# A change to a kernel

A Trainium2 kernel in Tile. Each change is traced through the code before it is run; then its result is given, and at the end why.

## The inputs

From the reference program:

~~~python
D_MODEL = 2048
BATCH = 1
SEQ = 256
DEPTH = 2
CHUNK = 64
N_META = 16
D_FF = 4 * D_MODEL
MIX_WIDTH = D_MODEL
POOL_WIDTH = MIX_WIDTH // 2
POOL_WINDOWS = (2, 4, 8, 16)
POOL_GROUP = POOL_WIDTH // len(POOL_WINDOWS)
SSM_WIDTH = MIX_WIDTH - POOL_WIDTH
SSM_GROUP_CH = 16
SSM_GROUPS = SSM_WIDTH // SSM_GROUP_CH
SSM_STATE = 64
DT_MIN = 0.001
DT_MAX = 0.1
HEAD_DIM = 128
N_HEADS = D_MODEL // HEAD_DIM
N_KV_HEADS = 4
KV_GROUP = N_HEADS // N_KV_HEADS
IDX_HEADS = 16
IDX_DIM = 64
ROPE_THETA = 500000.0
ROPE_FRAC = 4
TOPK_MAX = 256
Q_BLOCK = 128
EPS = 1e-6
N_EVEN = (DEPTH + 1) // 2
N_ODD = DEPTH // 2
Q_W = N_HEADS * HEAD_DIM
KV_W = N_KV_HEADS * HEAD_DIM
IQ_W = IDX_HEADS * IDX_DIM
C_IN_WIDTH = Q_W + 2 * KV_W + IQ_W + IDX_DIM + IDX_HEADS
kernel_name = 'hybrid_pool_s5_dsa_block'
_drawn_inputs = setup_inputs
def setup_inputs(seed: int = 0) -> dict:
    key = jax.random.key(seed)
    ks = jax.random.split(key, 24)
    f32 = jnp.float32
    def nrm(k, shape, s):
        return jax.random.normal(k, shape, f32) * s
    n_idx = jnp.arange(SSM_STATE, dtype=f32)
    return {
        'x': nrm(ks[0], (BATCH, SEQ, D_MODEL), 1.0),
        'meta': nrm(ks[1], (N_META, D_MODEL), 1.0),
        'norm_g': 1.0 + nrm(ks[2], (DEPTH, 4, D_MODEL), 0.02),
        'ab_w_in': nrm(ks[3], (N_EVEN, D_MODEL, MIX_WIDTH), D_MODEL ** -0.5),
        'pool_w': nrm(ks[4], (N_EVEN, len(POOL_WINDOWS), POOL_GROUP, POOL_GROUP), POOL_GROUP ** -0.5),
        'pool_scale': 1.0 + nrm(ks[5], (N_EVEN, POOL_WIDTH), 0.02),
        's5_lambda_re': -0.5 + nrm(ks[6], (N_EVEN, SSM_GROUPS, SSM_STATE), 0.01),
        's5_lambda_im': math.pi * n_idx + nrm(ks[7], (N_EVEN, SSM_GROUPS, SSM_STATE), 0.01),
        's5_log_dt': jax.random.uniform(ks[8], (N_EVEN, SSM_GROUPS), f32, math.log(DT_MIN), math.log(DT_MAX)),
        's5_b_re': nrm(ks[9], (N_EVEN, SSM_GROUPS, SSM_STATE, SSM_GROUP_CH), (2.0 * SSM_GROUP_CH) ** -0.5),
        's5_b_im': nrm(ks[10], (N_EVEN, SSM_GROUPS, SSM_STATE, SSM_GROUP_CH), (2.0 * SSM_GROUP_CH) ** -0.5),
        's5_c_re': nrm(ks[11], (N_EVEN, SSM_GROUPS, SSM_GROUP_CH, SSM_STATE), (2.0 * SSM_STATE) ** -0.5),
        's5_c_im': nrm(ks[12], (N_EVEN, SSM_GROUPS, SSM_GROUP_CH, SSM_STATE), (2.0 * SSM_STATE) ** -0.5),
        's5_d': nrm(ks[13], (N_EVEN, SSM_GROUPS, SSM_GROUP_CH), 1.0),
        's5_w_glu': nrm(ks[14], (N_EVEN, SSM_WIDTH, SSM_WIDTH), SSM_WIDTH ** -0.5),
        'ab_w_out': nrm(ks[15], (N_EVEN, MIX_WIDTH, D_MODEL), MIX_WIDTH ** -0.5),
        'c_w_in': nrm(ks[16], (N_ODD, D_MODEL, C_IN_WIDTH), D_MODEL ** -0.5),
        'c_w_out': nrm(ks[17], (N_ODD, Q_W, D_MODEL), Q_W ** -0.5),
        'mlp_w1': nrm(ks[18], (DEPTH, D_MODEL, D_FF), D_MODEL ** -0.5),
        'mlp_w2': nrm(ks[19], (DEPTH, D_FF, D_MODEL), D_FF ** -0.5),
    }
def setup_inputs(seed=0):
    import zlib
    import numpy as np
    out = dict(_drawn_inputs(seed))
    spreads = {}
    factors = {}
    for name, (base, spread) in spreads.items():
        noise = np.random.default_rng([zlib.crc32(name.encode()), seed]).standard_normal(out[name].shape)
        drawn = base * np.exp(spread * noise) if base else spread * noise
        out[name] = __import__('jax').numpy.asarray(drawn.astype(out[name].dtype))
    for name, factor in factors.items():
        out[name] = (out[name] * factor).astype(out[name].dtype)
    return out
~~~

## The kernel

This version passes the check below. Parts that the changes do not touch are left out, as marked.

~~~python
import math
from contextlib import ExitStack, nullcontext
import numpy as np
import concourse.bass as bass
import concourse.tile as tile
from concourse import mybir
F32 = mybir.dt.float32
F32R = mybir.dt.float32r
I32 = mybir.dt.int32
AF = mybir.ActivationFunctionType
ALU = mybir.AluOpType
AX = mybir.AxisListType.X
MULT, ADD, SUB, MAX = ALU.mult, ALU.add, ALU.subtract, ALU.max
T = 272
D = 2048
META = 16
CHUNK = 64
EPS = 1e-6
NCH = 16
WINDOWS = (2, 4, 8, 16)
L = 8
NK = T // L
NUNIT = 8
TOPK = 64
NH = 16
HD = 128
NEG = -3.0e38
MASKED = 1.0e30
MAGIC = 12582912.0
N_HALF = 684
def f32split(x, bits):
    m, e = math.frexp(x)
    return math.ldexp(math.floor(m * 2 ** bits) / 2 ** bits, e)
class Stream:
    def __init__(self, nc, tc, wall, raw, wp):
        self.nc, self.tc, self.wall, self.raw, self.wp, self.hold = nc, tc, wall, raw, wp, None
        self.plan = []
        self.last = None
        self.marks = []
    def slots(self, pool, bufs, first=True):
        x, y = [(pool, bufs)] * bufs, [(self.wp, 4)] * 4
        self.pools, self.start = x + y if first else y + x, len(self.plan)
    def mark(self, label):
        self.marks.append((label, self.last.ins.name))
    def next(self, what, size=1024, whole=False):
        nc, i = self.nc, len(self.plan)
        self.plan.append(what)
        src = self.raw.tile([128, 1024], F32, name="wraw")
        n = 256 if i == 0 else 1024
        for o in range(0, 1024, n):
            nc.sync.dma_start(out=src[:, o:o + n], in_=self.wall[i][:, o:o + n])
        if whole:
            return src
        if self.hold and i >= self.hold[0]:
            with self.tc.issue_after(self.hold[1]), self.tc.issue_after(self.hold[2]):
                return self.parts(i, src, size)
        return self.parts(i, src, size)
    def parts(self, i, src, size):
        nc = self.nc
        hl, bufs = self.pools[(i - self.start) % len(self.pools)]
        hi = hl.tile([128, 1024], F32R, name="whi", bufs=bufs)
        lo = hl.tile([128, 1024], F32R, name="wlo", bufs=bufs)
        n = 256 if i == 0 else size
        for o in range(0, size, n):
            x = slice(o, o + n)
            nc.scalar.activation(out=hi[:, x], in_=src[:, x], func=AF.Copy)
            nc.vector.tensor_tensor(out=lo[:, x], in0=src[:, x], in1=hi[:, x].bitcast(F32), op=SUB)
        return hi, lo
def build(ctx, nc, tc, A, out, dbg=None, stop=None):
    vec, act, pe, sp, pool = nc.vector, nc.scalar, nc.tensor, nc.sync, nc.gpsimd
    sq = nc.gpsimd
    dbg = dbg or (lambda name, ap: None)
    keep = ctx.enter_context(tc.tile_pool(name="keep", bufs=1))
    resid = ctx.enter_context(tc.tile_pool(name="resid", bufs=2))
    apool = ctx.enter_context(tc.tile_pool(name="apool", bufs=4))
    wr = ctx.enter_context(tc.tile_pool(name="wr", bufs=4))
    small = ctx.enter_context(tc.tile_pool(name="small", bufs=3))
    tmp = ctx.enter_context(tc.tile_pool(name="tmp", bufs=4))
    mm = ctx.enter_context(tc.tile_pool(name="mm", bufs=2, space=bass.MemoryType.PSUM))
    sd = ctx.enter_context(tc.tile_pool(name="sd", bufs=4, space=bass.MemoryType.PSUM))
    dram = ctx.enter_context(tc.tile_pool(name="dram", bufs=1, space=bass.MemoryType.DRAM))
    wp = ctx.enter_context(tc.tile_pool(name="wp", bufs=4))
    st = Stream(nc, tc, A["wall"], wr, wp)
    ones = keep.tile([128, 128], F32, name="ones")
    vec.memset(ones, 1.0)
    eps = keep.tile([128, 1], F32, name="eps")
    vec.memset(eps, EPS)
    act.activation(out=eps, in_=eps, func=AF.Copy)
    g_t = keep.tile([128, 2, 4, NCH], F32, name="g_t")
    act.dma_start(out=g_t, in_=A["gT"])
    h = [resid.tile([128, 8, T], F32, name="h") for _ in range(2)]
    def load_h(c, n=4, queue=sp):
        queue.dma_start(out=h[c // 8][:, c % 8:c % 8 + n, :], in_=A["hT"][:, c:c + n, :])
# ... lines 94 to 96 left out
    ident = keep.tile([128, 128], F32, name="ident")
    spare = keep.tile([128, 1], F32, name="spare")
    vec.memset(spare, 1.0)
    def hx(c, t0=0):
        return h[c // 8][:, c % 8, t0:]
    def hx2(c, k, t0=0):
        return h[c // 8][:, c % 8:c % 8 + k, t0:]
    def pt2():
        return mm.tile([128, 2, 512], F32, name="mm")
    def ps1():
        return sd.tile([128, 512], F32, name="sd")
    def busy(o, k, after=None):
        with tc.high_priority(600):
            for _ in range(k):
                with tc.issue_after(after) if after else nullcontext():
                    after = pe.matmul(out=o[:, 384:512], lhsT=ones, rhs=ones, start=True, stop=True, skip_group_check=True).ins
    class Pair:
        def __init__(self, wide):
            self.t = [pt2()] if wide else [ps1(), ps1()]
        def m(self, i):
            return self.t[0][:, i, :] if len(self.t) == 1 else self.t[i]
        def spans(self, n, o=0):
            if len(self.t) == 1:
                return [(0, 2, self.t[0][:, :, o:o + n])]
            return [(i, 1, x[:, None, o:o + n]) for i, x in enumerate(self.t)]
    def tt(out, in0, in1, op):
        return vec.tensor_tensor(out=out, in0=in0, in1=in1, op=op)
    def soon():
        return tc.high_priority(600)
    def stt(out, in0, scalar, in1, op0, op1):
        return vec.scalar_tensor_tensor(out=out, in0=in0, scalar=scalar, in1=in1, op0=op0, op1=op1)
    def tsc(out, in0, s1, s2, op0, op1=None):
        if op1 is None:
            vec.tensor_scalar(out=out, in0=in0, scalar1=s1, scalar2=None, op0=op0)
        else:
            vec.tensor_scalar(out=out, in0=in0, scalar1=s1, scalar2=s2, op0=op0, op1=op1)
    def copy(out, in_, scale=1.0):
        return act.activation(out=out, in_=in_, func=AF.Copy, scale=scale)
    def split(hi, lo, src):
        copy(hi, src)
        tt(lo, src, hi.bitcast(F32), SUB)
    def three(o, wh, wl, ah, al, first, last):
        pe.matmul(out=o, lhsT=wh, rhs=ah, start=first, stop=False)
        pe.matmul(out=o, lhsT=wh, rhs=al, start=False, stop=False)
        st.last = pe.matmul(out=o, lhsT=wl, rhs=ah, start=False, stop=last)
    def two(o, wh, wl, both, ah, first, last):
        pe.matmul(out=o, lhsT=wh, rhs=both, start=first, stop=False, skip_group_check=True)
        st.last = pe.matmul(out=o[:, :256], lhsT=wl, rhs=ah, start=False, stop=last, skip_group_check=True)
    def linear(name, groups, kcs, actf, n, row0=0, col0=0, before=None, mid=None, m_outer=False,
               wide=None):
        pts = [Pair(i < 2 and not m_outer) for i in range(len(groups))]
        nq = len(kcs) // 4
        def product(pt, w, q, i, m):
            s = slice(i * 256 + m * 128, i * 256 + m * 128 + 128)
            c, ends = kcs[4 * q + i], (q == 0 and i == 0, q == nq - 1 and i == 3)
            if wide:
                two(pt.m(m), w[0][:, s], w[1][:, s], wide(c), actf(c)[0], *ends)
            else:
                three(pt.m(m)[:, :n], w[0][:, s], w[1][:, s], *actf(c), *ends)
        for q in range(nq):
            if before:
                before(q)
            for pt, g in zip(pts, groups):
                w = st.next((name, row0 + q * 512, 4, col0 + g * 256, 256))
                if mid and pt is pts[0]:
                    mid(q)
                for i, m in [(i, m) for m in range(2) for i in range(4)] if m_outer and q == nq - 1 else \
                        [(i, m) for i in range(4) for m in range(2)]:
                    product(pt, w, q, i, m)
        return pts
    class Sums:
        def __init__(self, n, late=2):
            self.n, self.late, self.squares = n, late, []
            self.acc = small.tile([128, T], F32, name="sqacc", bufs=2)
        def add(self, c, src):
            n = self.n
            if c == 0:
                act.activation(out=self.acc[:, :n], in_=src, func=AF.Square)
                return
            sq = tmp.tile([128, T], F32, name="sq", tag="t1", bufs=4)
            act.activation(out=sq[:, :n], in_=src, func=AF.Square)
            if c < NCH - self.late:
                tt(self.acc[:, :n], self.acc[:, :n], sq[:, :n], ADD)
            else:
                self.squares.append(sq)
        def totals(self, w, t0=0, runs=4, ps=None):
            ps = ps or ps1()
            parts = [self.acc] + self.squares
            for j, x in enumerate(parts):
                for i in range(runs):
                    self.end = pe.matmul(out=ps[:w, i:i + 1], lhsT=x[:, t0 + i * w:t0 + i * w + w], rhs=ones[:, 0:1],
                                         start=j == 0 and i == 0, stop=j == len(parts) - 1, skip_group_check=True)
            return ps
    def rstd_from(ps, w, n=4):
        v, s, r, t = (small.tile([128, 4], F32, name=x)[:w, :n] for x in ("nv", "ns", "nr", "nt"))
        act.activation(out=s, in_=ps[:w, :n], func=AF.Sqrt, bias=eps[:w], scale=1.0 / D)
        tsc(v, ps[:w, :n], 1.0 / D, EPS, MULT, ADD)
        vec.reciprocal(out=v, in_=v)
        tt(r, s, v, MULT)
        stt(t, s, -0.5, r, MULT, MULT)
        stt(r, t, 1.5, r, ADD, MULT)
        return r
    def root_table(last):
        with tc.issue_after(last.ins):
            act.activation(out=spare, in_=spare, func=AF.Sqrt)
    def bcast(r, w, ps=None):
        ps = ps or ps1()
        dg = tmp.tile([128, T], F32, name="dg", tag="t1", bufs=4)[:w, :4 * w]
        tt(dg.rearrange("p (i q) -> p i q", i=4), ident[:w, None, :w].to_broadcast([w, 4, w]),
           r[:, :, None].to_broadcast([w, 4, w]), MULT)
        bcast.last = pe.matmul(out=ps[:, :4 * w], lhsT=ones[:w, :], rhs=dg, start=True, stop=True, skip_group_check=True)
        return ps[:, :4 * w]
    def keep_bcast(r, w, ps=None):
        o = small.tile([128, T], F32, name="rb", bufs=2)
        copy(o[:, :4 * w], bcast(r, w, ps))
        return o
    def act_tiles():
        hi = [apool.tile([128, 8, T], F32R, name="a") for _ in range(2)]
        lo = [apool.tile([128, 8, T], F32R, name="a") for _ in range(2)]
        return hi, lo
    def side_by_side():
        x = [apool.tile([128, 8, T], F32R, name="a").rearrange("p (c s) t -> p c s t", s=2) for _ in range(4)]
        return [[y[:, :, s, :] for y in x] for s in range(2)] + [x]
    def chunk(hl, s, c, t0=0, n=None):
        k = 16 // len(hl[s])
        return hl[s][c // k][:, c % k, t0:t0 + (n or T - t0)]
    def acts(hl, t0=0, n=None):
        return lambda c: (chunk(hl, 0, c, t0, n), chunk(hl, 1, c, t0, n))
    def normed_split(layer, i, c, hl, t0=0):
        hi, lo = chunk(hl, 0, c, t0), chunk(hl, 1, c, t0)
        g = g_t[:, layer, i, c:c + 1]
        x = copy(hi, hx(c, t0), scale=g)
        stt(lo, hx(c, t0), g, hi.bitcast(F32), MULT, SUB)
        return x
    def residual(layer, i, mix, sums, t0, after):
        n = T - t0
        bt = ps1()
        ps = sums.totals(n // 4)
# ... lines 235 to 239 left out
        kept = small.tile([128, T], F32, name="rb", bufs=2)[:, :n]
        d = []
        def quarter(q):
            for c in (0, 1, 2) if q == 0 else (4 * q, 4 * q + 2):
# ... lines 244 to 247 left out
                t = tmp.tile([128, 2, T], F32, name="rt", tag="t2", bufs=4)[:, :k, :n]
# ... lines 249 to 256 left out
    def mlp(layer, a, t0, hpool, quarter):
        n = T - t0
        aget = acts(a, t0, n)
        wide = (lambda c: a[2][c // 4][:, c % 4, :, t0:]) if len(a) == 3 else None
        r = []
        sums = Sums(n, 0)
        facc = [resid.tile([128, 8, T], F32, name="acc") for _ in range(2)]
        def fx(c, k):
            return facc[c // 8][:, c % 8:c % 8 + k, :n]
        osums = Sums(n)
        w1, w2 = f"w1_{layer}", f"w2_{layer}"
        def squares(q):
            quarter(q)
            for c in range(max(0, 4 * q - 4), 4 * q):
                sums.add(c, hx(c, t0))
        def last_squares(q):
            if q == 3:
                for c in range(12, 16):
                    sums.add(c, hx(c, t0))
        def taken(g, pt, force=False):
            o = {}
            for (m, k, x), (_, _, y) in zip(pt.spans(n), pt.spans(n, 256 if wide else 0)):
                if force or wide:
                    o[g, m] = tmp.tile([128, 2, T], F32, name="rl", tag="t2", bufs=4)[:, :k, :n]
                    copy(o[g, m], y if wide else x)
                    if wide:
                        tt(o[g, m], o[g, m], x, ADD)
            return o
        def out1(g, pt, raws, fh, fl):
            raws = raws or taken(g, pt)
            for m, k, x in pt.spans(n):
                c = 2 * g + m
                rb = r[0][:, None, :n].to_broadcast([128, k, n])
                rl = raws[g, m] if raws else tmp.tile([128, 2, T], F32, name="rl", tag="t2", bufs=4)[:, :k, :n]
                stt(rl, rl if raws else x, 0.0, rb, MAX, MULT)
                act.activation(out=rl, in_=rl, func=AF.Square)
                split(fh[c // 8][:, c % 8:c % 8 + k, :n], fl[c // 8][:, c % 8:c % 8 + k, :n], rl)
        for b in range(4):
            fh = [hpool.tile([128, 8, T], F32R, name="f") for _ in range(2)]
            fl = [hpool.tile([128, 8, T], F32R, name="f") for _ in range(2)]
# ... lines 297 to 305 left out
                def spread(q):
                    if q == 2:
                        with tc.high_priority(250), tc.issue_after(st.last.ins):
                            r.append(keep_bcast(root, n // 4, ps))
                        for g, pt in zip(gs, pts):
                            out1(g, pt, raws, fh, fl)
# ... lines 312 to 337 left out
        return fx, osums
    def by_tokens(get, pts, name, row, col, qs, t_outer=False):
        ws = [st.next((name, row + 256 * q, 2, col, 512)) for q in qs]
        order = [(j, i, t) for j in range(len(qs)) for i in range(2) for t in range(2)]
        for j, i, t in sorted(order, key=lambda x: x[2]) if t_outer else order:
            (hi, lo), c = ws[j], 2 * qs[j] + i
            ah, al = get(c)
            s, w = slice(128 * t, 128 * t + 128), slice(512 * i, 512 * i + 512)
            three(pts[t], ah[:, s], al[:, s], hi[:, w], lo[:, w], c == 0, c == NCH - 1)
    def tail(b, fget, facc):
        f = [x.rearrange("p c t -> p (c t)")[:, :D] for x in facc]
        if b == 3:
            ht = [apool.tile([128, 8, T], F32, name="a").rearrange("p c t -> p (c t)")[:, :D] for _ in range(2)]
            gb = apool.tile([128, 8, T], F32, name="a").rearrange("p c t -> p (c t)")[:, :D]
# ... lines 352 to 358 left out
        ss = small.tile([128, 2, 4], F32, name="ss", bufs=1)
        for g in range(4):
# ... lines 361 to 368 left out
            for t in range(2):
# ... lines 370 to 374 left out
                if b == 3:
                    sq = tmp.tile([128, 2 * T], F32, name="sq", tag="t2", bufs=4)[:, :512]
                    act.activation(out=sq, in_=x, func=AF.Square, accum_out=ss[:, t, g:g + 1])
                    fg = tmp.tile([128, 2 * T], F32, name="fg", tag="t2", bufs=4)[:, :512] if end else x
# ... lines 379 to 387 left out
    def mixer0(mx):
        a = act_tiles()
        aget = acts(a)
        kd = dram.tile([NUNIT, 128, 15 * 16], F32, name="kd")
        qd = dram.tile([NUNIT, 128, 1024], F32, name="qd")
        lam = mx.tile([128, 3, 32], F32, name="lam")
        Uf = mx.tile([128, 64 * NK + 32], F32, name="U")
        Sf = mx.tile([128, 64 * NK + 32], F32, name="S")
        U, S = (x[:, :64 * NK].rearrange("p (x k) -> p x k", k=NK) for x in (Uf, Sf))
        for x in (Uf, Sf):
            pool.memset(x[:, 64 * NK:], 0.0)
        un = resid.tile([128, 8, T], F32, name="acc")
        w = T // 4
        tags = {"q": 2, "w": 1, "p": 2, "m1": 2, "qq": 2, "ut": 2}
        same = {"qq": "m1", "qr": "q", "yt": "ut", "pwa": "q", "pwb": "w"}
        def st_tile(name):
            tag = same.get(name, name)
            return mx.tile([128, 4 * T if tag == "p" else 1024], F32, name=name, tag=tag, bufs=tags[tag])[:, :1024]
        sums0 = Sums(T, 0)
        def squares(q):
            for c in range(4 * q, 4 * q + 4):
                sums0.add(c, hx(c))
        def prepare(q):
            if q == 0:
                act.dma_start(out=lam, in_=A["lam"])
                sq.dma_start(out=ident, in_=A["ident"])
            for c in range(4 * q, 4 * q + 4):
                normed_split(0, 0, c, a)
            if q:
                squares(q - 1)
        def ahead(q):
            if q < 3:
                load_h(4 * q + 4)
        def u_out(gs, pts):
            for g, pt in zip(gs, pts):
                for m, k, x in pt.spans(T):
                    tt(un[:, 2 * g + m:2 * g + m + k, :], x, rb[:, None, :].to_broadcast([128, k, T]), MULT)
# ... lines 425 to 444 left out
        pw = ssm_powers(mx, lam, st_tile)
        tz = []
        def toeplitz():
            p = len(tz)
            t = resid.tile([128, 8 * T], F32, name="tz", tag="h")[:, :2048].rearrange("p (u g x) -> p u g x", u=2, g=8)
            src = kd[2 * p:2 * p + 2].rearrange("u (g c) x -> c (u g) x", c=16)
            for j in range(L):
                sq.dma_start(out=t[16 * j:16 * j + 16].rearrange("p u g x -> p (u g) x"),
                             in_=src[:, :, 112 - 16 * j:240 - 16 * j])
            tz.append(t)
        work = ssm_tables(mx, pw, st_tile, u_in, U, S, kd, qd, toeplitz)
        count = [0]
        def fill(q):
            if count[0] % 3 == 0:
                next(work)
            count[0] += 1
        for g in (3,):
            u_out([g], linear("ab_in", [g], range(16), aget, T, col0=1024, before=fill))
        st.mark("in_ssm")
        up = resid.tile([128, 8, T], F32, name="acc")
        rc = mx.tile([128, 4, 16], F32, name="rc")
        sq.dma_start(out=rc, in_=A["rcount"])
        psc = mx.tile([128, 8], F32, name="psc")
        sq.dma_start(out=psc, in_=A["pscale"])
        def difference(g, win):
            u = up[:, 2 * g:2 * g + 2, :]
            cur, sh = u, 1
            while sh < win:
                nxt = tmp.tile([128, 2, T], F32, name="win", tag="t2", bufs=4)
                copy(nxt[:, :, :sh], cur[:, :, :sh])
                tt(nxt[:, :, sh:], cur[:, :, sh:], cur[:, :, :T - sh], ADD)
                cur, sh = nxt, sh * 2
            tt(cur[:, :, :16], cur[:, :, :16], rc[:, g:g + 1, :].to_broadcast([128, 2, 16]), MULT)
            stt(u[:, :, 16:], cur[:, :, 16:], 1.0 / win, u[:, :, 16:], MULT, SUB)
            tt(u[:, :, :16], cur[:, :, :16], u[:, :, :16], SUB)
        for g, win in enumerate(WINDOWS):
            pt, = linear("ab_in", [g], range(16), aget, T, before=fill)
            tt(up[:, 2 * g:2 * g + 2, :], pt.t[0][:, :, :T], rb[:, None, :].to_broadcast([128, 2, T]), MULT)
            difference(g, win)
        st.mark("in_pool")
        yp = [apool.tile([128, 8, T], F32R, name="a") for _ in range(2)]
        for g in range(4):
            if g % 2 == 0:
                wp = st.next(("pool", g * 256, 4, 0, 256), whole=True)
            pt = pt2()
            for k in range(2):
                for m in range(2):
                    o = (g % 2) * 512 + k * 256 + m * 128
                    st.last = pe.matmul(out=pt[:, m, :T], lhsT=wp[:, o:o + 128], rhs=up[:, 2 * g + k, :],
                                        start=k == 0, stop=k == 1)
            for m in range(2):
                c = 2 * g + m
                copy(yp[0][:, c, :], pt[:, m, :T], scale=psc[:, c:c + 1])
                stt(yp[1][:, c, :], pt[:, m, :T], psc[:, c:c + 1], yp[0][:, c, :].bitcast(F32), MULT, SUB)
        dbg("yp_hi", yp[0].bitcast(F32))
        st.mark("pool_w")
        g2 = [mx.tile([128, 4 * T], F32, name=f"g2{i}", tag="p", bufs=2).rearrange("p (c t) -> p c t", c=4) for i in range(2)]
        gl = [apool.tile([128, 8, T], F32R, name="a") for _ in range(2)]
        mix = [resid.tile([128, 8, T], F32, name="acc") for _ in range(2)]
        yget = lambda c: (yp[0][:, c, :], yp[1][:, c, :])
        def rest():
            for _ in work:
                yield
            yield from y_out(mx, pw, st_tile, Uf, Sf, S, toeplitz, tz, qd, gl, g2, turned)
        turned = []
        outs = rest()
        for g in range(8):
            pt, = linear("ab_out", [g], range(8), yget, T, before=lambda q: next(outs, None))
            copy(mix[g // 4][:, (2 * g) % 8:(2 * g) % 8 + 2, :], pt.t[0][:, :, :T])
        for _ in outs:
            pass
        st.mark("out1")
        ys = [apool.tile([128, 8, T], F32R, name="a") for _ in range(2)]
        gget = lambda c: (gl[0][:, c, :], gl[1][:, c, :])
        for gs in ([0, 1, 2], [3]):
            with tc.issue_after(turned[0]):
                pts = linear("glu", gs, range(8), gget, T)
            for g, pt in zip(gs, pts):
                for m, k, x in pt.spans(T):
                    c = slice(2 * g + m, 2 * g + m + k)
                    w2 = tmp.tile([128, 2, T], F32, name="rl", tag="t2", bufs=4)[:, :k]
# ... lines 526 to 533 left out
        h[:] = [resid.tile([128, 8, T], F32, name="h") for _ in range(2)]
        for q in range(4):
            load_h(4 * q)
        sums = Sums(T)
# ... lines 538 to 547 left out
    def ssm_powers(mx, lam, st_tile):
        space = [st_tile("pwa"), st_tile("pwb")]
        n = [0]
        def t(dt=F32, w=32):
            if (n[0] % 1024) + w > 1024:
                n[0] += 1024 - n[0] % 1024
            x = space[n[0] // 1024][:, n[0] % 1024:n[0] % 1024 + w]
            n[0] += w
            return x.bitcast(dt) if dt != F32 else x
# ... lines 557 to 608 left out
        def floor_half(o, x):
            tsc(o, x, 0.5, -0.25, MULT, ADD)
            tsc(o, o, MAGIC, None, ADD)
            tsc(o, o, MAGIC, None, SUB)
# ... lines 613 to 639 left out
        vec.reciprocal(out=den, in_=den)
# ... lines 641 to 648 left out
        f1 = mx.tile([128, 32, 2], F32, name="f1")
        f2 = mx.tile([128, 32, 2], F32, name="f2")
# ... lines 651 to 673 left out
        ard = mx.tile([128, 32, 2, 9], F32, name="ard")
        aix = mx.tile([128, 32, 2, 9], F32, name="aix")
        for i in range(2):
            vec.tensor_copy(ard[:, :, i, :], pr)
        vec.tensor_copy(aix[:, :, 0, :], pi)
        tsc(aix[:, :, 1, :], pi, -1.0, None, MULT)
        return f1, f2, ard, aix
    def ssm_tables(mx, pw, st_tile, u_in, U, S, kd, qd, toeplitz):
        f1, f2, ard, aix = pw
        kp = [mx.tile([128, 15 * 16], F32, name=f"kp{i}") for i in range(2)]
        xb = [mx.tile([128, 8, 2, 16], F32, name=f"xb{i}") for i in range(2)]
        for i in range(2):
            pool.memset(kp[i][:, :112], 0.0)
            pool.memset(xb[i], 0.0)
        sh = [128, 8, 8, 16]
        dk = mx.tile([128, NUNIT, 16], F32, name="dk")
        sq.dma_start(out=dk, in_=A["dk"])
        vec.memset(S[:, :, 0], 0.0)
        def first(i):
            bc = mx.tile([128, 528], F32, name="bc", tag="bc", bufs=2)[:, :512].rearrange("p (x a c) -> p x a c", x=4, a=8)
# ... lines 694 to 697 left out
            x1 = mx.tile([128, 8, 16], F32, name="x1", bufs=2)
            x2 = mx.tile([128, 8, 16], F32, name="x2", bufs=2)
# ... lines 700 to 726 left out
            return x1, x2, ad, ax
        def second(i, x1, x2, ad, ax):
            p, w = st_tile("p"), st_tile("w")
            p4, w4 = (x.rearrange("p (a j c) -> p a j c", a=8, j=8) for x in (p, w))
# ... lines 731 to 734 left out
                m1 = st_tile("m1")
# ... lines 736 to 750 left out
        for i in range(NUNIT):
            x = first(i)
            yield
            u_in(i)
            second(i, *x)
            if i in (3, 5):
                toeplitz()
            yield
    def y_out(mx, pw, st_tile, Uf, Sf, S, toeplitz, tz, qd, gl, g2, turned):
        a8, x8 = pw[2][:, :, :, 8], pw[3][:, :, :, 8]
        qs = {}
        def load(i):
            qs[i] = st_tile("qr" if i % 2 else "qq")
            sq.dma_start(out=qs[i], in_=qd[i])
        def sums_of(p):
            yt = st_tile("yt")
            pc = [ps1(), ps1()]
            def at(u, g):
                return pc[g % 2][64 * u:64 * u + 64, 128 * (g // 2):128 * (g // 2) + 128]
            for g in range(8):
                for u in range(2):
                    x = NK * (16 * p + 8 * u + g)
                    pe.matmul(out=at(u, g), lhsT=Uf[:, x:x + 64], rhs=tz[p][:, u, g, :],
                              start=g < 2, stop=False, skip_group_check=True)
            for a in range(4):
                for r in range(2):
                    for g in range(2):
                        for u in range(2):
                            half = slice(64 * g, 64 * g + 64)
                            x = NK * (16 * p + 8 * u + 2 * a + r)
                            last = pe.matmul(out=at(u, 2 * a + g), lhsT=Sf[half, x:x + 64],
                                             rhs=qs[2 * p + u][half, 256 * a + 128 * r:256 * a + 128 * r + 128],
                                             start=False, stop=r == 1, skip_group_check=True)
            v = yt.rearrange("p (j g c) -> p g j c", g=8, j=L)
            for x in range(2):
                copy(v[:, x::2], pc[x].rearrange("p (a j c) -> p a j c", a=4, j=L))
            return yt, last.ins
        def turned_back(p, yt):
            n = 64 + NK
            y = tmp.tile([128, 2, T], F32, name="y", tag="t2", bufs=4)
            for x in range(2):
                pd = ps1()
                for j in range(4):
                    o = 128 * (4 * x + j)
                    last = pe.transpose(pd[:, n * j:n * j + n], yt[:n, o:o + 128], ident[:n, :n])
                for u in range(2):
                    (copy if u else vec.tensor_copy)(
                        y[:, u].rearrange("p (k j) -> p j k", j=L)[:, 4 * x:4 * x + 4, :],
                        pd[:, :4 * n].rearrange("p (j k) -> p j k", k=n)[:, :, 64 * u:64 * u + NK])
            w = tmp.tile([128, 2, T], F32, name="w", tag="t2", bufs=4)
            act.activation(out=w, in_=y, func=AF.Square)
            tsc(w, w, 0.044715, 1.0, MULT, ADD)
            tt(w, w, y, MULT)
            act.activation(out=w, in_=w, func=AF.Tanh, scale=math.sqrt(2.0 / math.pi))
            i = 2 * p
            z = g2[i // 4][:, i % 4:i % 4 + 2, :]
            stt(z, w, 1.0, y, ADD, MULT)
            copy(gl[0][:, i:i + 2, :], z, scale=0.5)
            stt(gl[1][:, i:i + 2, :], z, 0.5, gl[0][:, i:i + 2, :].bitcast(F32), MULT, SUB)
            return last.ins
        for k in range(2, NK):
            hp = S[:, :, k - 1].rearrange("p (a r) -> p a r", r=2)
            hk = S[:, :, k].rearrange("p (a r) -> p a r", r=2)
            w1 = mx.tile([128, 32, 2], F32, name="w1", bufs=2)
            w2 = mx.tile([128, 32, 2], F32, name="w2", bufs=2)
            tt(w1, a8, hp, MULT)
            tt(w2, x8, hp[:, :, ::-1], MULT)
            tt(hk, hk, w1, ADD)
            tt(hk, hk, w2, ADD)
            if k == 16:
                for i in range(4):
                    load(i)
                for _ in range(2):
                    toeplitz()
            if k % 4 == 0:
                yield
        yield
        end, yts = None, []
        for step in range(NUNIT // 2 + 1):
            with soon():
                if step < NUNIT // 2:
                    if step + 2 < NUNIT // 2:
                        load(2 * step + 4)
                        load(2 * step + 5)
                    with tc.issue_after(end) if end else nullcontext():
                        yt, end = sums_of(step)
                    yts.append(yt)
                    yield
                if step:
                    with tc.issue_after(end):
                        end = turned_back(step - 1, yts[step - 1])
                    yield
        turned.append(end)
    def mixer1(a, at, quarter):
        aget = acts(a)
        scale = HD ** -0.5
        nkeys = (META + 128, T)
        first = (0, META + 128)
        gs = [0, 1, 2]
        sums = Sums(T, 0)
        def squares(q):
            quarter(q)
            for c in range(max(0, 4 * q - 4), 4 * q):
                sums.add(c, hx(c))
        def last_squares(q):
            if q == 3:
                for c in range(12, 16):
                    sums.add(c, hx(c))
        pts = linear("c_in", gs, range(16), aget, T, col0=2048, before=squares, mid=last_squares)
        rbank, xbank = ps1(), ps1()
        with tc.high_priority(250):
            root = rstd_from(sums.totals(T // 4, ps=rbank), T // 4)
        xk = xbank[:, :T]
        def index_keys(x):
            hi, lo = st.next(("c_in", 1024 * x, 8, 4096, 80), 640)
            for i in range(8):
                ah, al = aget(8 * x + i)
                three(xk[:80, :], hi[:, 80 * i:80 * i + 80], lo[:, 80 * i:80 * i + 80], ah, al,
                      x == 0 and i == 0, x == 1 and i == 7)
        index_keys(0)
        with tc.high_priority(250), tc.issue_after(st.last.ins):
            rb = keep_bcast(root, T // 4, rbank)
        slot = resid.tile([128, 8 * T], F32, name="acc")
        K = slot[:, :4 * T].rearrange("p (h t) -> p h t", h=4)
        bias = slot[:, 4 * T:6 * T].rearrange("p (q t) -> p q t", q=2)
        KI = slot[:, 6 * T:7 * T]
        V = at.tile([128, 3, 512], F32, name="V")
        rk = at.tile([32, 4, T], F32, name="rk", tag="xs", bufs=2)
        sp.dma_start(out=rk, in_=A["rope_k"])
        rp = at.tile([128, 2, 2, 24], F32, name="rp")
        sp.dma_start(out=rp, in_=A["rope_q"])
        def kv_out(g, pt):
            for m, k, x in pt.spans(T):
                rbb = rb[:, None, :].to_broadcast([128, k, T])
                if g < 2:
                    tt(K[:, 2 * g + m:2 * g + m + k, :], x, rbb, MULT)
                    continue
                vt = tmp.tile([128, 2, T], F32, name="vt", tag="t2", bufs=4)[:, :k]
                tt(vt, x, rbb, MULT)
                for i in range(k):
                    pv = ps1()
                    for c in range(3):
                        n = min(128, T - 128 * c)
                        pe.transpose(pv[:n, 128 * c:128 * c + 128], vt[:, i, 128 * c:128 * c + n], ident)
                    o = 256 * (g - 2) + 128 * (m + i)
                    copy(V[:, 0:2, o:o + 128], pv[:, 0:256].rearrange("p (c d) -> p c d", c=2))
                    copy(V[:16, 2, o:o + 128], pv[:16, 256:384])
        for g, pt in zip(gs, pts):
            kv_out(g, pt)
        index_keys(1)
        rq = small.tile([128, 2], F32, name="rq", bufs=1)
        vec.tensor_copy(rq, rstd_from(sums.totals(128, META, 2), 128, 2))
        tt(KI[0:64], xk[0:64, :], rb[0:64], MULT)
        tt(KI[64:80], xk[64:80, :], rb[64:80], MULT)
        sw = at.tile([32, 4, T], F32, name="sw", tag="xs", bufs=2)
        vec.stream_shuffle(out=sw, in_=K[0:32], mask=[(i + 16) % 32 for i in range(32)])
        tt(sw, sw, rk[:, 1:2, :].to_broadcast([32, 4, T]), MULT)
        tt(K[0:32], K[0:32], rk[:, 0:1, :].to_broadcast([32, 4, T]), MULT)
        tt(K[0:32], K[0:32], sw, ADD)
        sk = at.tile([32, 4, T], F32, name="sk", tag="xs", bufs=2)[:, 0, :]
        vec.stream_shuffle(out=sk, in_=KI[0:32], mask=[(i + 8) % 16 if i < 16 else i for i in range(32)])
# ... lines 912 to 914 left out
        wi = small.tile([128, 2, 16], F32, name="wi", bufs=1)
        pw = ps1()
# ... lines 917 to 920 left out
        def queries(col, hd, r0, nh):
# ... lines 922 to 935 left out
            x = at.tile([128, 2, 512], F32, name="xs", tag="xs", bufs=2)
# ... lines 937 to 942 left out
            w = at.tile([128, 4, 2, nh, half], F32, name="rw", tag="rw")
# ... lines 944 to 950 left out
        QI = resid.tile([128, 8, T], F32, name="acc")
# ... lines 952 to 962 left out
        for hh in range(16):
            s = slice(64 * (hh % 2), 64 * (hh % 2) + 64)
            rl = tmp.tile([128, 2 * T], F32, name="rl", tag="t2", bufs=4)
# ... lines 966 to 977 left out
        mk = tmp.tile([128, 2, T], F32, name="mk", tag="t2", bufs=4)
        sp.dma_start(out=mk, in_=A["mask"])
        wk = tmp.tile([128, 2, T], F32, name="wk", tag="t2", bufs=4)
        for t in range(2):
# ... lines 982 to 985 left out
            for r in range(TOPK // 8):
                m8 = small.tile([128, 8], F32, name="m8", bufs=2)
# ... lines 988 to 992 left out
        ao = [at.tile([128, 2, 256], F32R, name="ao", bufs=16) for _ in range(NH)]
        qts, lgs, pts = {}, {}, {}
        def project(g):
            for x in queries(512 * g, 128, 0, 4):
                yield
            for i in range(4):
                pq = ps1()
                for t in range(2):
                    pe.transpose(pq[:, 128 * t:128 * t + 128], x[:, t, 128 * i:128 * i + 128], ident)
                qt = at.tile([128, 256], F32, name="qt", bufs=5)
                copy(qt, pq[:, :256])
                qts[4 * g + i] = qt
        def weigh(hh):
            qt, kv = qts[hh], hh // 4
            lg = tmp.tile([128, 2, T], F32, name="lg", tag="t2", bufs=4)
            sm = small.tile([128, 2, 4], F32, name="sm")
# ... lines 1009 to 1022 left out
        def turned(hh):
            lg = lgs.pop(hh)
            p0 = tmp.tile([128, 384], F32, name="p0", tag="t2", bufs=4)
            p1 = at.tile([16, 128], F32, name="p1", bufs=3)
# ... lines 1027 to 1036 left out
        def attend(hh):
            (p0, p1), kv = pts.pop(hh), hh // 4
            po = ps1()
            o = slice(128 * kv, 128 * kv + 128)
            pe.matmul(out=po[:, 0:256], lhsT=V[:, 0, o], rhs=p0[:, 0:256], start=True, stop=False)
            pe.matmul(out=po[:, 128:256], lhsT=V[:, 1, o], rhs=p0[:, 256:384], start=False, stop=False)
            pe.matmul(out=po[:, 64:128], lhsT=V[:16, 1, o], rhs=p1[:, 0:64], start=False, stop=False)
            pe.matmul(out=po[:, 192:256], lhsT=V[:16, 2, o], rhs=p1[:, 64:128], start=False, stop=True)
            hi, lo = ao[hh][:, 0], ao[hh][:, 1]
            copy(hi, po[:, :256])
            tt(lo, po[:, :256], hi.bitcast(F32), SUB)
        pt, = linear("c_in", [3], range(16), aget, T, col0=2048)
        first_queries = project(0)
        for _ in range(3):
# ... lines 1051 to 1053 left out
        for _ in first_queries:
# ... lines 1055 to 1072 left out
        mix = [resid.tile([128, 8, T], F32, name="acc") for _ in range(2)]
        sums = Sums(256)
# ... lines 1075 to 1089 left out
    def to_next(layer, i, a, t0=0):
        return lambda c: normed_split(layer, i, c, a, t0)
    def scope(name, bufs):
        return tc.tile_pool(name=name, bufs=bufs, reuse_waits="tile")
    with scope("mx", 1) as mx:
        st.slots(mx, 0)
        mix, sums = mixer0(mx)
# ... lines 1097 to 1100 left out
        f, sums = mlp(0, a, 0, hp, quarter)
# ... lines 1102 to 1105 left out
        mix, sums = mixer1(a, at, quarter)
# ... lines 1107 to 1112 left out
def pair_layout(x):
    g, n = x.shape[:2]
    r = x.reshape((g // 2, 2 * n) + x.shape[2:])
    return np.moveaxis(r, 1, 0)
# ... lines 1117 to 1145 left out
    for half in (16, 8):
# ... lines 1147 to 1168 left out
def matrices(x):
    m = {"ab_in": x["ab_w_in"][0], "ab_out": x["ab_w_out"][0], "glu": x["s5_w_glu"][0],
         "pool": x["pool_w"][0].reshape(1024, 256), "c_in": x["c_w_in"][0], "c_out": x["c_w_out"][0]}
    for i in range(2):
        m[f"w1_{i}"] = x["mlp_w1"][i]
        m[f"w2_{i}"] = x["mlp_w2"][i]
    return m
def pack(plan, x):
    m = matrices(x)
    wall = np.zeros((len(plan), 128, 1024), np.float32)
    for i, (name, row, nk, col, nc) in enumerate(plan):
        w = m[name][row:row + 128 * nk, col:col + nc].reshape(nk, 128, nc)
        wall[i, :, :nk * nc] = w.transpose(1, 0, 2).reshape(128, nk * nc)
    return wall
def kernel(**inputs):
# ... lines 1184 to 1189 left out
    A = {k: nc.dram_tensor(k, v.shape, F32, kind="ExternalInput").ap() for k, v in arrays.items()}
    A["wall"] = nc.dram_tensor("wall", (N_HALF, 128, 1024), F32, kind="ExternalInput").ap()
    out = nc.dram_tensor("out", (T - META, D), F32, kind="ExternalOutput").ap()
# ... lines 1193 to 1199 left out
~~~

## The check

Each version is built for the chip and then run in the instruction-level simulator with its race detector on. The run must end, and the outputs must be finite and agree with the reference within bounds. A version can fail by a data race, a semaphore race, a deadlock, NaN or inf, wrong values, a read of memory that it has not written, or a refusal by the build. The simulator fills memory that was never written with NaN and refuses most reads of bytes that still belong to an earlier tile. Tile gives a tile its slot at its first write; tiles of one tag take their slots in the order in which the code first writes them, while other ready work may be reordered; a deadlock over slots is found when the kernel is built.

## Change 1, to the kernel above

~~~diff
--- before.py
+++ after.py
@@ -27,7 +27,7 @@
 NEG = -3.0e38
 MASKED = 1.0e30
 MAGIC = 12582912.0
-N_HALF = 684
+N_HALF = 686
 def f32split(x, bits):
     m, e = math.frexp(x)
     return math.ldexp(math.floor(m * 2 ** bits) / 2 ** bits, e)
@@ -449,8 +449,8 @@
             t = resid.tile([128, 8 * T], F32, name="tz", tag="h")[:, :2048].rearrange("p (u g x) -> p u g x", u=2, g=8)
             src = kd[2 * p:2 * p + 2].rearrange("u (g c) x -> c (u g) x", c=16)
             for j in range(L):
-                sq.dma_start(out=t[16 * j:16 * j + 16].rearrange("p u g x -> p (u g) x"),
-                             in_=src[:, :, 112 - 16 * j:240 - 16 * j])
+                toeplitz.last = sq.dma_start(out=t[16 * j:16 * j + 16].rearrange("p u g x -> p (u g) x"),
+                                             in_=src[:, :, 112 - 16 * j:240 - 16 * j]).ins
             tz.append(t)
         work = ssm_tables(mx, pw, st_tile, u_in, U, S, kd, qd, toeplitz)
         count = [0]
@@ -477,25 +477,27 @@
             tt(cur[:, :, :16], cur[:, :, :16], rc[:, g:g + 1, :].to_broadcast([128, 2, 16]), MULT)
             stt(u[:, :, 16:], cur[:, :, 16:], 1.0 / win, u[:, :, 16:], MULT, SUB)
             tt(u[:, :, :16], cur[:, :, :16], u[:, :, :16], SUB)
-        for g, win in enumerate(WINDOWS):
-            pt, = linear("ab_in", [g], range(16), aget, T, before=fill)
-            tt(up[:, 2 * g:2 * g + 2, :], pt.t[0][:, :, :T], rb[:, None, :].to_broadcast([128, 2, T]), MULT)
-            difference(g, win)
-        st.mark("in_pool")
         yp = [apool.tile([128, 8, T], F32R, name="a") for _ in range(2)]
-        for g in range(4):
-            if g % 2 == 0:
-                wp = st.next(("pool", g * 256, 4, 0, 256), whole=True)
+        def pooled(g):
+            wp = st.next(("pool", g * 256, 2, 0, 256), whole=True)
             pt = pt2()
             for k in range(2):
                 for m in range(2):
-                    o = (g % 2) * 512 + k * 256 + m * 128
+                    o = k * 256 + m * 128
                     st.last = pe.matmul(out=pt[:, m, :T], lhsT=wp[:, o:o + 128], rhs=up[:, 2 * g + k, :],
                                         start=k == 0, stop=k == 1)
             for m in range(2):
                 c = 2 * g + m
                 copy(yp[0][:, c, :], pt[:, m, :T], scale=psc[:, c:c + 1])
                 stt(yp[1][:, c, :], pt[:, m, :T], psc[:, c:c + 1], yp[0][:, c, :].bitcast(F32), MULT, SUB)
+        for g, win in enumerate(WINDOWS):
+            pt, = linear("ab_in", [g], range(16), aget, T, before=fill)
+            tt(up[:, 2 * g:2 * g + 2, :], pt.t[0][:, :, :T], rb[:, None, :].to_broadcast([128, 2, T]), MULT)
+            difference(g, win)
+            if g:
+                with tc.issue_after(st.last.ins):
+                    pooled(g - 1)
+        st.mark("in_pool")
         dbg("yp_hi", yp[0].bitcast(F32))
         st.mark("pool_w")
         g2 = [mx.tile([128, 4 * T], F32, name=f"g2{i}", tag="p", bufs=2).rearrange("p (c t) -> p c t", c=4) for i in range(2)]
@@ -505,11 +507,17 @@
         def rest():
             for _ in work:
                 yield
-            yield from y_out(mx, pw, st_tile, Uf, Sf, S, toeplitz, tz, qd, gl, g2, turned)
-        turned = []
+            yield from y_out(mx, pw, st_tile, Uf, Sf, S, toeplitz, tz, qd, gl, g2, turned, anchor)
+        turned, anchor = [], []
         outs = rest()
+        def between(q):
+            if q == 1 and g == 0:
+                pooled(3)
+            if q == 0 and g == 7:
+                anchor.append(st.last.ins)
+            next(outs, None)
         for g in range(8):
-            pt, = linear("ab_out", [g], range(8), yget, T, before=lambda q: next(outs, None))
+            pt, = linear("ab_out", [g], range(8), yget, T, before=between)
             copy(mix[g // 4][:, (2 * g) % 8:(2 * g) % 8 + 2, :], pt.t[0][:, :, :T])
         for _ in outs:
             pass
@@ -677,9 +685,17 @@
             vec.tensor_copy(ard[:, :, i, :], pr)
         vec.tensor_copy(aix[:, :, 0, :], pi)
         tsc(aix[:, :, 1, :], pi, -1.0, None, MULT)
-        return f1, f2, ard, aix
+        steps = [(ard[:, :, :, 8], aix[:, :, :, 8])]
+        for i in range(3):
+            (r, x), (r2, x2, w) = steps[-1], (mx.tile([128, 32, 2], F32, name=f"step{i}{j}") for j in range(3))
+            tt(r2, r, r, MULT)
+            tt(w, x, x, MULT)
+            tt(r2, r2, w, SUB)
+            stt(x2, r, 2.0, x, MULT, MULT)
+            steps.append((r2, x2))
+        return f1, f2, ard, aix, steps
     def ssm_tables(mx, pw, st_tile, u_in, U, S, kd, qd, toeplitz):
-        f1, f2, ard, aix = pw
+        f1, f2, ard, aix, _ = pw
         kp = [mx.tile([128, 15 * 16], F32, name=f"kp{i}") for i in range(2)]
         xb = [mx.tile([128, 8, 2, 16], F32, name=f"xb{i}") for i in range(2)]
         for i in range(2):
@@ -756,29 +772,31 @@
             if i in (3, 5):
                 toeplitz()
             yield
-    def y_out(mx, pw, st_tile, Uf, Sf, S, toeplitz, tz, qd, gl, g2, turned):
-        a8, x8 = pw[2][:, :, :, 8], pw[3][:, :, :, 8]
+    def y_out(mx, pw, st_tile, Uf, Sf, S, toeplitz, tz, qd, gl, g2, turned, anchor):
         qs = {}
         def load(i):
             qs[i] = st_tile("qr" if i % 2 else "qq")
             sq.dma_start(out=qs[i], in_=qd[i])
-        def sums_of(p):
-            yt = st_tile("yt")
-            pc = [ps1(), ps1()]
-            def at(u, g):
-                return pc[g % 2][64 * u:64 * u + 64, 128 * (g // 2):128 * (g // 2) + 128]
+        pcs = {}
+        def at(p, u, g):
+            return pcs[p][g % 2][64 * u:64 * u + 64, 128 * (g // 2):128 * (g // 2) + 128]
+        def own(p):
+            pcs[p] = [ps1(), ps1()]
             for g in range(8):
                 for u in range(2):
                     x = NK * (16 * p + 8 * u + g)
-                    pe.matmul(out=at(u, g), lhsT=Uf[:, x:x + 64], rhs=tz[p][:, u, g, :],
-                              start=g < 2, stop=False, skip_group_check=True)
+                    last = pe.matmul(out=at(p, u, g), lhsT=Uf[:, x:x + 64], rhs=tz[p][:, u, g, :],
+                                     start=g < 2, stop=False, skip_group_check=True)
+            return last.ins
+        def carried(p):
+            yt, pc = st_tile("yt"), pcs[p]
             for a in range(4):
                 for r in range(2):
                     for g in range(2):
                         for u in range(2):
                             half = slice(64 * g, 64 * g + 64)
                             x = NK * (16 * p + 8 * u + 2 * a + r)
-                            last = pe.matmul(out=at(u, 2 * a + g), lhsT=Sf[half, x:x + 64],
+                            last = pe.matmul(out=at(p, u, 2 * a + g), lhsT=Sf[half, x:x + 64],
                                              rhs=qs[2 * p + u][half, 256 * a + 128 * r:256 * a + 128 * r + 128],
                                              start=False, stop=r == 1, skip_group_check=True)
             v = yt.rearrange("p (j g c) -> p g j c", g=8, j=L)
@@ -808,36 +826,51 @@
             copy(gl[0][:, i:i + 2, :], z, scale=0.5)
             stt(gl[1][:, i:i + 2, :], z, 0.5, gl[0][:, i:i + 2, :].bitcast(F32), MULT, SUB)
             return last.ins
-        for k in range(2, NK):
-            hp = S[:, :, k - 1].rearrange("p (a r) -> p a r", r=2)
-            hk = S[:, :, k].rearrange("p (a r) -> p a r", r=2)
-            w1 = mx.tile([128, 32, 2], F32, name="w1", bufs=2)
-            w2 = mx.tile([128, 32, 2], F32, name="w2", bufs=2)
-            tt(w1, a8, hp, MULT)
-            tt(w2, x8, hp[:, :, ::-1], MULT)
-            tt(hk, hk, w1, ADD)
-            tt(hk, hk, w2, ADD)
-            if k == 16:
-                for i in range(4):
-                    load(i)
-                for _ in range(2):
-                    toeplitz()
-            if k % 4 == 0:
-                yield
-        yield
-        end, yts = None, []
+        Sr = S.rearrange("p (a r) k -> p a r k", r=2)
+        def onward(step, to, frm):
+            r, x = step
+            n = len(range(*to.indices(NK)))
+            w1, w2 = (st_tile(y)[:, :64 * n].rearrange("p (a r k) -> p a r k", a=32, r=2) for y in ("w", "yt"))
+            shape = [128, 32, 2, n]
+            tt(w1, r[:, :, :, None].to_broadcast(shape), Sr[:, :, :, frm], MULT)
+            tt(w2, x[:, :, :, None].to_broadcast(shape), Sr[:, :, ::-1, frm], MULT)
+            tt(Sr[:, :, :, to], Sr[:, :, :, to], w1, ADD)
+            tt(Sr[:, :, :, to], Sr[:, :, :, to], w2, ADD)
+        s8, s16, s32, s64 = pw[4]
+        for i in range(4):
+            load(i)
+        for p in range(2):
+            own(p)
+            toeplitz()
+        for step, to, frm in ((s8, slice(2, 33, 2), slice(1, 32, 2)), (s16, slice(4, 33, 4), slice(2, 31, 4)),
+                              (s32, slice(8, 33, 8), slice(4, 29, 8)), (s64, slice(16, 17), slice(8, 9)),
+                              (s64, slice(24, 25), slice(16, 17)), (s64, slice(32, 33), slice(24, 25)),
+                              (s32, slice(12, 29, 8), slice(8, 25, 8)), (s16, slice(6, 31, 4), slice(4, 29, 4)),
+                              (s8, slice(3, 34, 2), slice(2, 33, 2))):
+            with soon():
+                onward(step, to, frm)
+            yield
+        while not anchor:
+            yield
+        end, yts = anchor[0], []
+        def behind():
+            return tc.issue_after(end)
         for step in range(NUNIT // 2 + 1):
             with soon():
                 if step < NUNIT // 2:
+                    if step > 1:
+                        with behind():
+                            end = own(step)
                     if step + 2 < NUNIT // 2:
-                        load(2 * step + 4)
-                        load(2 * step + 5)
-                    with tc.issue_after(end) if end else nullcontext():
-                        yt, end = sums_of(step)
+                        with tc.issue_after(toeplitz.last):
+                            load(2 * step + 4)
+                            load(2 * step + 5)
+                    with behind():
+                        yt, end = carried(step)
                     yts.append(yt)
                     yield
                 if step:
-                    with tc.issue_after(end):
+                    with behind():
                         end = turned_back(step - 1, yts[step - 1])
                     yield
         turned.append(end)
@@ -858,18 +891,17 @@
                     sums.add(c, hx(c))
         pts = linear("c_in", gs, range(16), aget, T, col0=2048, before=squares, mid=last_squares)
         rbank, xbank = ps1(), ps1()
-        with tc.high_priority(250):
-            root = rstd_from(sums.totals(T // 4, ps=rbank), T // 4)
-        xk = xbank[:, :T]
+        xk, root = xbank[:, :T], []
         def index_keys(x):
             hi, lo = st.next(("c_in", 1024 * x, 8, 4096, 80), 640)
             for i in range(8):
+                if x == 0 and i == 4:
+                    with tc.high_priority(250), tc.issue_after(st.last.ins):
+                        root.append(rstd_from(sums.totals(T // 4, ps=rbank), T // 4))
                 ah, al = aget(8 * x + i)
                 three(xk[:80, :], hi[:, 80 * i:80 * i + 80], lo[:, 80 * i:80 * i + 80], ah, al,
                       x == 0 and i == 0, x == 1 and i == 7)
         index_keys(0)
-        with tc.high_priority(250), tc.issue_after(st.last.ins):
-            rb = keep_bcast(root, T // 4, rbank)
         slot = resid.tile([128, 8 * T], F32, name="acc")
         K = slot[:, :4 * T].rearrange("p (h t) -> p h t", h=4)
         bias = slot[:, 4 * T:6 * T].rearrange("p (q t) -> p q t", q=2)
@@ -895,9 +927,11 @@
                     o = 256 * (g - 2) + 128 * (m + i)
                     copy(V[:, 0:2, o:o + 128], pv[:, 0:256].rearrange("p (c d) -> p c d", c=2))
                     copy(V[:16, 2, o:o + 128], pv[:16, 256:384])
+        index_keys(1)
+        with tc.high_priority(250), tc.issue_after(st.last.ins):
+            rb = keep_bcast(root[0], T // 4, rbank)
         for g, pt in zip(gs, pts):
             kv_out(g, pt)
-        index_keys(1)
         rq = small.tile([128, 2], F32, name="rq", bufs=1)
         vec.tensor_copy(rq, rstd_from(sums.totals(128, META, 2), 128, 2))
         tt(KI[0:64], xk[0:64, :], rb[0:64], MULT)
~~~

### Trace

1. The diff, in order.
   - `N_HALF` goes from 684 to 686.
   - `toeplitz` keeps its last DMA as `toeplitz.last`.
   - The pool product becomes `pooled(g)`. It runs inside the `ab_in` loop for g-1 and reads `up`, writes `yp` (apool tag "a") and takes one "mm" tile. `yp` is now first written inside that loop.
   - `between` replaces the lambda: `pooled(3)` at g=0, q=1, and an anchor at g=7, q=0.
   - `steps` adds nine [128,32,2] tiles to `mx`.
   - `sums_of` is split into `own` and `carried`, sharing "sd" banks through `pcs`.
   - The serial scan over S becomes nine `onward` steps using tags "w" and "ut".
   - `mixer1` moves the root into `index_keys(0)`, and moves the broadcast and `kv_out` behind `index_keys(1)`.

2. The weight count. The old code called `st.next` for "pool" at g=0 and g=2, two pieces. The new code calls it for g=0..3, four pieces. 684 + 2 = 686. A piece is `("pool", g*256, 2, 0, 256)`, so `pack` fills 2*256 = 512 columns. `o = k*256 + m*128` ends at 384+128 = 512. The index `up[:, 2*g + k, :]` is unchanged. This agrees.

3. `toeplitz.last`. The slots are tag "h", two buffers. tz0 and tz1 are made at units 3 and 5. `own(0)` reads tz0, then `toeplitz()` writes tz2; `own(1)` reads tz1, then tz3 follows. Each new tile follows the last reader of an older one in code order, so this chain has no cycle of its own.

4. The data order of `pooled`. `pooled(0)` is called after `difference(1, 4)`, and `up` chunks 0 and 1 were finished by `difference(0, 2)`. `pooled(3)` is called before the q=1 products of `ab_out` g=0. Those q=0 products read chunks 0 to 3 of `yp`, written by `pooled(0)` and `pooled(1)`. Chunks 6 and 7 come from `pooled(3)`, just before q=1 needs chunks 4 to 7. Every read is behind its write.

5. The slots of `yp`. Question: is there room for `yp` while `ab_in` still runs? `apool` has `bufs=4`, and tag "a" is shared by name. `act_tiles()` makes two `hi` and two `lo` tiles under `name="a"`, four in all, filled by `normed_split(0, 0, c, a)`. All four slots are therefore held by `a`. The `ab_in` loop reads `a` through `aget` over `range(16)` in every group. `chunk` uses k = 8, so chunks 0-7 read hi[0] and lo[0], and chunks 8-15 read hi[1] and lo[1]. The first of these to be finished, hi[0] and lo[0], have their last reads in q=1 of the g=3 product.
   In the old order `yp` was written after that whole loop. In the new order the first write is `copy(yp[0][:, c, :], pt[:, m, :T], ...)` in `pooled(0)`, after the g=1 product. That copy must therefore wait for matmuls of g=3. A wait alone is not yet a hang, so the other resource has to be counted.

6. The slots of `pt`. `linear` with one group makes `Pair(True)`, which is one `pt2()`; `pooled` also takes a `pt2()`. Tag "mm" has `bufs=2`. First writes, in code order: ab_in g0, g1, pooled(0), g2, pooled(1), g3, pooled(2).
   - g0 takes slot 0 and g1 takes slot 1. Both are emptied by the `tt` into `up`, which needs no "a" slot.
   - pooled(0) takes one slot, say 0. Its four matmuls run. Its readers are the copy and `stt` into `yp`, which wait for a slot of tag "a". Slot 0 stays held.
   - g2 takes slot 1, runs, and its `tt` into `up` frees it.
   - pooled(1) takes slot 1. Its readers write the same `yp` tiles, which still have no slot. Slot 1 stays held.
   - g3 needs a third slot. Both are held.
   
   The cycle is: `yp[0]` waits for the release of a tile of `a`; that release waits for g3's matmuls; those wait for an "mm" slot; the slots wait for the evacuations of pooled(0) and pooled(1), which write `yp`.

7. Can reordering break it? The scheduler may place weight splits ahead of the blocked ACT copy, so the weight stream is no obstacle to g2. For g3 to get through, its first write would have to come before that of pooled(1) or pooled(0). Tiles of one tag are first written in code order, so it cannot pass either. `issue_after(st.last.ins)` only pins pooled behind the preceding product on PE, and offers no way round. Could another route empty the banks? GpSimd and DMA cannot reach PSUM, as the Trainium skill's PSUM page says, and the only readers in the code are these copies and `stt`s. Do the left-out lines free `a` sooner? The printed g=2 and g=3 products read `aget` themselves, so no earlier release is possible. The cycle stands on every schedule.

8. `between`. `fill` runs 4 + 16 = 20 times and advances `work` at counts 0,3,...,18, seven times. Sixteen yields leave nine for the first calls of `outs`. Call 10 enters `y_out`, and call 15 is g=7, q=0, which fills `anchor` first. Sixteen calls give seven `onward` steps; the final drain gives the other two, and then `while not anchor` is false. The Python loop ends. `g` is mixer0's loop variable and is seen by the closure.

9. `onward`. The recurrence is S[k] += a·S[k-1] for k = 2..33 with S[0] = 0. Up-sweep: evens 2..32 with s8, then 4..32 by 4 with s16, and 8..32 by 8 with s32. The serial s64 steps complete 16 from 8, 24 from 16 and 32 from 24. Down-sweep: 12, 20, 28 from 8, 16, 24; then 6..30 from 4..28; then 3..33 from 2..32. The largest n is 16, so 64*16 = 1024 fits the temporaries. Source and destination columns are disjoint in every step. `steps` squares as r²-x² and 2rx, and the sign held in x carries through. The values are right.

10. `own` and `carried`. `own(0)` and `own(1)` hold all four "sd" banks. The products in that stretch use "mm", and `own(2)` comes in code after `carried(0)` and `carried(1)`. Step 0 runs `carried(0)`; step 1 runs `carried(1)` and then `turned_back(0)`, whose `ps1()` takes a bank that `carried(0)` has emptied. No second cycle appears here.

11. `mixer1`. The third product takes two "sd" banks, and `rbank` and `xbank` take two. `rb` is written before the first `kv_out`, and the copy in `keep_bcast` frees `rbank` before the `pv` tiles are needed. `xbank` is finished by `index_keys(1)` and read by the `KI` lines. This closes.

12. Weighing. The scan, the counts and the new reads hold. The fault is the early first write of `yp`: four "a" slots held by `a` until the g=3 product, and two "mm" slots held by pooled(0) and pooled(1) until `yp` has a slot. It depends on no timing and is met while slots are being allotted, before any value is computed. The forecast is a deadlock over slots, reported at build.

Verdict before the run: it deadlocks (chance of passing: 4 in 100).

### Result

The version deadlocked.

~~~text
DeadlockException: Deadlock detected!
Tile a_987 (needed by I-1343, InstActivation from kernel.py::134) is waiting for a slot of tag 'a' (without tag= or offset=, a tile's tag is its name) of pool 'apool' (bufs=4); all of that tag's slots are held by a_102, a_103, a_104, a_105.
Tile whi_1834 (needed by I-1836, InstActivation from kernel.py::66) is waiting for a slot of tag 'whi' (without tag= or offset=, a tile's tag is its name) of pool 'wp' (bufs=4); all of that tag's slots are held by whi_1583, whi_1613, whi_1672, whi_1702.
Tile mm_1580 (needed by I-1587, InstMatmult from kernel.py::139) is waiting for a slot of tag 'mm' (without tag= or offset=, a tile's tag is its name) of pool 'mm' (bufs=2); all of that tag's slots are held by mm_1338, mm_1571.
Tile wraw_1993 (needed by I-1994, InstDMACopy from kernel.py::51) is waiting for a slot of tag 'wraw' (without tag= or offset=, a tile's tag is its name) of pool 'wr' (bufs=4); all of that tag's slots are held by wraw_1746, wraw_1832, wraw_1862, wraw_1902.
Tile h_3364 (needed by I-3366, InstDMACopy from kernel.py::93) is waiting for a slot of tag 'h' (without tag= or offset=, a tile's tag is its name) of pool 'resid' (bufs=2); all of that tag's slots are held by tz_2508, tz_2535.
Tile qq_2815 (needed by I-2816, InstDMACopy from kernel.py::779) is waiting for a slot of tag 'm1' of pool 'mx' (bufs=2); all of that tag's slots are held by qq_2482, qq_2486.
Tile qr_2817 (needed by I-2818, InstDMACopy from kernel.py::779) is waiting for a slot of tag 'q' of pool 'mx' (bufs=2); all of that tag's slots are held by qr_2484, qr_2488.
If the tiles on a line above must be live at the same time, raise bufs= for their tag or give some of them another tag.
  line 1227, in kernel: with tile.TileContext(nc) as tc, ExitStack() as ctx:
~~~

## Trying a fix

Steps 5 and 6 found it. `a_987` is `yp[0]`, written at line 134 while `a_102` to `a_105` hold tag "a"; `mm_1580`, the last `ab_in` product, waits on the pooled banks `mm_1338` and `mm_1571`. The first `pooled` calls must follow that product.

~~~diff
--- before.py
+++ after.py
@@ -495,7 +495,7 @@
             tt(up[:, 2 * g:2 * g + 2, :], pt.t[0][:, :, :T], rb[:, None, :].to_broadcast([128, 2, T]), MULT)
             difference(g, win)
-            if g:
-                with tc.issue_after(st.last.ins):
-                    pooled(g - 1)
+        with tc.issue_after(st.last.ins):
+            for g in range(3):
+                pooled(g)
         st.mark("in_pool")
         dbg("yp_hi", yp[0].bitcast(F32))
~~~

With the last `ab_in` product ahead of every `pooled` call, the four "a" tiles finish without needing `yp`, and each pooled bank can empty. The three products can still fill PE during `difference(3, 16)`, and `pooled(3)` stays inside `ab_out`. The piece count stays 686. Remaining risks are faults the deadlock hid: four "sd" banks held by `own`, and rounding in the new scan. Chance of passing: 82 in 100.

The patched version passed the check.

The run confirms that the patch cures the fault and that the rest of the change passes with it; the patched version was not run on a chip. It gives up `pooled(0)` and `pooled(1)` between earlier `ab_in` products. "The first `pooled` calls must follow that product" is too wide: with `pooled(0)` alone ahead, one "mm" slot stays free by count, though that was not run.

## Why change 1 failed

The deciding rule comes from the stated check: a tile gets its slot at its first write, and tiles of one tag are first written in code order. Before the change, `yp` was first written after the whole `ab_in` loop. The g=3 product could then finish with `a` while no "mm" slot waited for `yp`, and the four "a" slots came free on their own.

On a chip. The build stops while the instructions are being ordered, so no program exists and nothing reaches a chip.

The trace in hindsight. Steps 5 to 7 decided it, and the message bears them out. Step 3 stands: `for p in range(2)` runs `own(p)` and then `toeplitz()`, and the message lists tz_2508 and tz_2535 merely as holders. The scan, bank and `mixer1` code of steps 9 to 11 is unchanged in the patched version, whose pass agrees with those steps without testing any of them alone.

To carry over. When a consumer is moved into the loop that feeds it, check whether its output's first write needs a slot still held by the loop's own operands, and count the PSUM tiles that stay full while it waits.
